# A change to a kernel

A Trainium2 kernel in raw Bass. Each change is traced through the code before it is run; then its result is given, and at the end why.

## The inputs

From the reference program:

~~~python
D_MODEL = 1024
BATCH = 1
SEQ = 512
DEPTH = 2
CHUNK = 64
N_MIXERS = 2
FOX_HEADS = 8
FOX_HEAD_DIM = D_MODEL // FOX_HEADS
Q_BLOCK = 128
RET_HEADS = 4
RET_QK_DIM = D_MODEL // RET_HEADS
RET_V_DIM = 2 * D_MODEL // RET_HEADS
D_FF = -(-8 * D_MODEL // (3 * 256)) * 256
ROPE_BASE = 10000.0
EPS = 1e-6
N_FOX_LAYERS = (DEPTH + 1) // 2
N_RET_LAYERS = DEPTH // 2
N_NSA_LAYERS = (DEPTH + N_MIXERS - 1) // N_MIXERS
N_DIFF_LAYERS = DEPTH // N_MIXERS
REL_BUCKETS = 32
REL_MAX_DIST = 128
N_BIAS_MAPS = 16
NSA_HEADS = 16
NSA_GROUPS = 4
NSA_HPG = NSA_HEADS // NSA_GROUPS
NSA_HEAD_DIM = D_MODEL // NSA_HEADS
NSA_WIDTH = NSA_HEADS * NSA_HEAD_DIM
NSA_KV = NSA_GROUPS * NSA_HEAD_DIM
CMP_BLOCK = 32
CMP_STRIDE = 16
CMP_HIDDEN = 2 * NSA_HEAD_DIM
SEL_BLOCK = 64
SEL_TOPK = 8
WINDOW = 512
NSA_QBLOCK = 64
NSA_SPLIT_SIZES = [NSA_WIDTH] + [NSA_KV] * 6 + [3 * NSA_HEADS, NSA_WIDTH]
NSA_IN = sum(NSA_SPLIT_SIZES)
DIFF_HEADS = 8
DIFF_HALF = D_MODEL // (2 * DIFF_HEADS)
def setup_inputs(seed=0):
    out = dict(first_inputs(seed))
    for name, value in second_inputs(seed + 1).items():
        if name != "x":
            out[name + "_2"] = value
    return out
def setup_inputs(seed=0):
    import zlib
    import numpy as np
    out = dict(_drawn_inputs(seed))
    spreads = {}
    factors = {}
    for name, (base, spread) in spreads.items():
        noise = np.random.default_rng([zlib.crc32(name.encode()), seed]).standard_normal(out[name].shape)
        drawn = base * np.exp(spread * noise) if base else spread * noise
        out[name] = __import__('jax').numpy.asarray(drawn.astype(out[name].dtype))
    for name, factor in factors.items():
        out[name] = (out[name] * factor).astype(out[name].dtype)
    return out
~~~

## The kernel

This version passes the check below. Parts that the changes do not touch are left out, as marked.

~~~python
import math
from contextlib import ExitStack
import numpy as np
import concourse.bass as bass
from concourse import mybir
F32 = mybir.dt.float32
F32R = mybir.dt.float32r
ACT = mybir.ActivationFunctionType
ALU = mybir.AluOpType
AX = mybir.AxisListType
S = 512
D = 1024
# ... lines 13 to 18 left out
RAW_SLOTS, HL_SLOTS = 4, 5
# ... lines 20 to 52 left out
def weight_chunks():
    chunks = []
    def block8(name, *cols):
        nk = 1024 // sum(n for _, n in cols)
        for r0 in range(0, D, nk * 128):
            chunks.append((name, r0, nk, cols))
# ... lines 59 to 102 left out
CHUNKS = weight_chunks()
class Tally:
# ... lines 105 to 113 left out
    def up(self, name, *keys, step=1):
        v = self.count.get(name, 0) + step
        self.count[name] = v
        for key in keys:
            self.value[name, key] = v
        self.newest[name.split("_")[0]] = (name, v)
        return self.sem(name), step
    def at(self, name, key):
        if self.counting:
            return self.sem(name), 0
        return self.sem(name), self.value[name, key]
# ... lines 125 to 140 left out
    def wait_ge(self, sem, value):
        if value and self.met.get(id(sem), 0) < value:
            self.met[id(sem)] = value
            self.do.wait_ge(sem, value)
# ... lines 145 to 148 left out
    for engine in ("pe", "act", "dve", "pool"):
# ... lines 150 to 152 left out
def memory(nc, ctx, I, C, out, scratch, kept):
    M = Memory()
    M.I, M.C, M.scratch = I, C, scratch
    M.kept = kept.rearrange("(t p) n -> p t n", p=128)
    M.x_rows = I["x"][0].rearrange("(t p) n -> p t n", p=128)
    M.out_rows = out[0].rearrange("(t p) n -> p t n", p=128)
    M.W = {
        "fox": I["fox_w_in"][0], "foxo": I["fox_w_out"][0], "ret": I["ret_w_in"][0], "reto": I["ret_w_out"][0],
        "ffi0": I["ffn_w_in"][0], "ffi1": I["ffn_w_in"][1], "ffo0": I["ffn_w_out"][0], "ffo1": I["ffn_w_out"][1],
        "nsa": I["nsa_w_in_2"][0], "nsao": I["nsa_w_out_2"][0], "diff": I["diff_w_in_2"][0], "diffo": I["diff_w_out_2"][0],
    }
    n = [0]
    def sb(stack, name, shape, dt=F32):
        n[0] += 1
        return stack.enter_context(nc.sbuf_tensor(f"{name}_{n[0]}", shape, dt))
    M.bank = [ctx.enter_context(nc.psum_tensor(f"bank{i}", [128, 512], F32)) for i in range(8)]
    with ExitStack() as stack:
        late_keys, late_values = sb(stack, "klx", [128, 4, S], F32R), sb(stack, "vcmp", [128, 4, 4, 64])
    M.X = sb(ctx, "x", [128, 4, D])
    M.HTh, M.HTl = sb(ctx, "hTh", [128, 8, S], F32R), sb(ctx, "hTl", [128, 8, S], F32R)
    M.ident = sb(ctx, "ident", [128, 128])
    M.xn = [sb(ctx, "xn", [128, D]) for _ in range(2)]
    M.raw = [sb(ctx, "raw", [128, 1024]) for _ in range(RAW_SLOTS)]
    M.hl = [(sb(ctx, "wh", [128, 1024], F32R), sb(ctx, "wl", [128, 1024], F32R)) for _ in range(HL_SLOTS)]
    M.smalls = sb(ctx, "smalls", [128, CELLS, 4])
    M.spare = [M.xn[k // 2][:, k % 2 * S:k % 2 * S + S] for k in range(4)]
    def norm_rows(stack):
        return sb(stack, "gain", [128, D]), sb(stack, "junk", [128, 512]), sb(stack, "cells", [128, 4, 8])
    M.norm = {}
# ... lines 182 to 199 left out
        M.ffn = [ffn()]
# ... lines 201 to 217 left out
    with ExitStack() as hold:
        a = M.nsa = Memory()
        a.Q0 = sb(hold, "qn", [128, 8, S], F32R)
        with ExitStack() as stack:
# ... lines 222 to 227 left out
            a.BT = [sb(stack, "bt", [128, 896]) for _ in range(2)]
# ... lines 229 to 259 left out
def chunk_views(M, n):
    _, _, nk, cols = CHUNKS[n]
    width = sum(k for _, k in cols)
# ... lines 263 to 269 left out
def turned(norm):
    def ready(k, t):
        for tt in (range(4) if t is None else (t,)):
            yield "act_ht", (norm, tt, k // 4)
            yield "dve_ht", (norm, tt, k // 4)
    return ready
def sp_program(sp, T, M):
    at, up = T.at, T.up
    def load_x(t):
        sp.do.dma_start(M.X[:, t, :], M.x_rows[:, t, :]).then_inc(*up(f"x{t}", "x", step=16))
    def load_weights(n):
        name, r0, nk, cols = CHUNKS[n]
        width = sum(k for _, k in cols)
# ... lines 283 to 287 left out
        for c0, k in cols:
# ... lines 289 to 313 left out
    at, up, I = T.at, T.up, M.I
# ... lines 315 to 331 left out
    at, up, f = T.at, T.up, M.fox
# ... lines 333 to 347 left out
    at, up, b = T.at, T.up, M.bias
# ... lines 349 to 356 left out
    at, up, r = T.at, T.up, M.ret
# ... lines 358 to 371 left out
                    *up("pool_rope", (w, n + 1), ("pair", c)))
                c += 1
    T.note("pool", "ret attention")
    T.note("pool", "ret gates")
    T.note("pool", "ret")
def pool_nsa(pool, T, M):
    at, up, a, I = T.at, T.up, M.nsa, M.I
    T.note("pool", "ffn1")
    T.note("pool", "nsa heads")
    stage_begins(pool, T, "ffn1")
    pool.do.dma_start(a.any[:, :], M.C["c_any"]).then_inc(*up("ldany", "any", step=16))
    pool.do.dma_start(M.kept, M.X[:, :, :]).then_inc(*up("stx", "kept", step=16))
    def load_bt(h):
        src = bass.AP(tensor=M.scratch.tensor, offset=M.scratch.offset + h * 1024, ap=[[1, 128], [1, 896]])
        pool.wait_ge(*at("ldscr", "scratch"))
        if h >= 2:
            pool.wait_ge(*at("act_exp", ("nsa", h - 2, 1, 3)))
        pool.do.dma_start(a.BT[h % 2][:, :], src).then_inc(*up(f"bt{h % 2}", h, step=16))
    def load_w1(n):
        src = I[f"nsa_cmp_w1_{n}_2"][0].rearrange("(t p) n -> p t n", p=128)
        for c in range(2):
            pool.do.dma_start(M.xn[c][:, :].rearrange("p (t n) -> p t n", t=8), src[:, 8 * c:8 * c + 8, :]).then_inc(
                *up(f"ldw1{n}", "w1", step=16))
    load_bt(0)
    for w in range(2):
        pool.do.memset(a.kvc[w][64:128, 0:4, 511:512], 0.0).then_inc(*up("pool_pad", (w, 0)))
        pool.wait_ge(*at("pool_pad", (w, 0)))
        pool.do.memset(a.kvc[w][:, 4, :], 0.0).then_inc(*up("pool_pad", (w, 1)))
        pool.wait_ge(*at("pool_pad", (w, 1)))
    for w, n in enumerate("kv"):
        pool.do.dma_start(a.per[:, w, :], I[f"nsa_cmp_pe_{n}_2"][0]).then_inc(*up("ldpe", "pe", step=16))
    for w, n in enumerate("kv"):
        for c in range(2):
            pool.do.dma_start(a.w2[:, w, c * 64:c * 64 + 64], I[f"nsa_cmp_w2_{n}_2"][0]).then_inc(*up("ldw2", "w2", step=16))
    pool.wait_ge(*at("stx", "kept"))
    pool.do.memset(a.vcmp[:, :, :, :], 0.0).then_inc(*up("pool_pad", "values"))
    pool.wait_ge(*at("pe_turned", ("n4", 2, 1)))
    pool.wait_ge(*at("pe_turned", ("n4", 3, 1)))
    load_w1("k")
    pool.wait_ge(*at("pe_cmp", ("hidden", 0)))
    load_w1("v")
    def weigh(n):
        h, br, i = n // 8, n // 4 % 2, n % 4
        buf, cell = a.rows[n % 6][:, 0:128 * (i + 1)], M.smalls[:, n % CELLS, 2:3]
        pool.wait_ge(*at("dve_gate", "any"))
        pool.wait_ge(*at("dve_recip", ("nsa", n)))
        pool.do.tensor_scalar(buf, buf, cell, a.gate[:, i, 3 * h + 1 + br:3 * h + 2 + br], ALU.mult, ALU.mult).then_inc(
            *up("pool_weigh", n))
# ... lines 420 to 432 stand in the diff
            pool.wait_ge(*at("pool_cmp", (h, "gate")))
            pool.do.tensor_tensor(x[:, :, 0:31], x[:, :, 0:31], y[:, :, 2:3].to_broadcast([128, 4, 31]), ALU.mult).then_inc(
                *up("pool_cmp", (h, "weighed")))
    def after(n):
        h, br, i = n // 8, n // 4 % 2, n % 4
        if br == 1 and i == 3 and h % 2:
            t = h // 2
            oh, ol = attended(M, t)
            pool.wait_ge(*at("act_o", t))
            pool.do.tensor_tensor(ol, a.prod[:, :], oh.bitcast(F32), ALU.subtract).then_inc(*up("pool_o", t))
    for n in range(128 + 6):
        if n < 128:
            scores(n)
        if 0 <= n - 1 < 128:
            weigh(n - 1)
        if 0 <= n - 6 < 128:
            after(n - 6)
    T.note("pool", "nsa attention")
def pool_residual(pool, T, M):
    stage_begins(pool, T, "nsa attention")
    for t in range(4):
        pool.do.dma_start(M.X[:, t, :], M.kept[:, t, :]).then_inc(*T.up(f"ldx{t}", "back", step=16))
def pool_diff(pool, T, M):
    at, up, d, I = T.at, T.up, M.diff, M.I
    T.note("pool", "nsa")
    stage_begins(pool, T, "nsa")
    for n, m in enumerate(("q1", "k1", "q2", "k2")):
        pool.do.dma_start(d.lq[:, n, :], I[f"diff_lambda_{m}_2"][0].partition_broadcast(128)).then_inc(*up("ldlq", "lq", step=16))
    pool.do.dma_start(d.subr[:, :], I["diff_subln_2"][0].rearrange("(t p) -> t p", p=128)).then_inc(*up("ldsub", "row", step=16))
    def load_bt(h):
        for m in range(2):
            k = 2 * h + m
            src = bass.AP(tensor=M.scratch.tensor, offset=M.scratch.offset + k * 1024 + 384, ap=[[1, 128], [1, 512]])
            if h >= 2:
                pool.wait_ge(*at("act_exp", ("diff", 4 * (h - 2) + 3, m)))
            pool.do.dma_start(d.BT[k % 4][:, :], src).then_inc(*up(f"btd{k % 4}", k, step=16))
    def weigh(n):
        i = n % 4
        b0, r0 = d.rows[n % 6][:, 0:128 * (i + 1)], M.smalls[:, 2 * n % CELLS, 2:3]
        r1 = M.smalls[:, (2 * n + 1) % CELLS, 2:3]
        if i < 3:
            pool.wait_ge(*at("dve_recip", ("diff", n, 0)))
            pool.do.tensor_scalar(b0, b0, r0, None, ALU.mult).then_inc(*up("pool_weigh", ("diff", n, 0)))
        pool.wait_ge(*at("dve_recip", ("diff", n, 1)))
        pool.wait_ge(*at("dve_lam", "lambda"))
        pool.do.tensor_scalar(r1, r1, d.lam[:, 4:5], None, ALU.mult).then_inc(*up("pool_weigh", ("diff", n, 1)))
    for n in range(32 + 1):
        if n == 0:
            load_bt(0)
        if n < 32 and n % 4 == 1 and n // 4 + 1 < 8:
            load_bt(n // 4 + 1)
        if n >= 1:
            weigh(n - 1)
    T.note("pool", "diff")
def halves(M):
    return lambda k: (M.HTh[:, k, :], M.HTl[:, k, :])
def pe_bank(pe, T, b):
    for name, key in pe.free[b]:
        pe.wait_ge(*T.at(name, key))
def pe_weights(pe, T, n):
    pe.wait_ge(*T.at("act_hi", n))
    pe.wait_ge(*T.at("dve_lo", n))
def pe_product(pe, T, M, tag, mode, rows, operand, ready, width, freed, late=None):
    banks = T.bank[tag] = pe.banks4()
    n_out = max(1, width // 128) if mode == "F" else 4
    if late:
        pe_late(pe, T, M, late)
    k0 = 0
    while k0 < rows:
        n = pe.use
        pe.use += 1
        wh, wl, nk = chunk_views(M, n)
        first, last = k0 == 0, k0 + nk == rows
        for o in range(n_out):
            b = banks[o]
            if first:
                pe_bank(pe, T, b)
            pe_weights(pe, T, n)
            for k in range(nk):
                for name, key in ready(k0 + k, None if mode == "F" else o):
                    pe.wait_ge(*T.at(name, key))
                h, l = operand(k0 + k)
                if mode == "F":
                    f1 = min(width, o * 128 + 128)
                    x, y = wh[:, k, o * 128:f1], wl[:, k, o * 128:f1]
                    dst, parts = M.bank[b][0:f1 - o * 128, :], [(x, h), (x, l), (y, h)]
                else:
                    dst, cols = M.bank[b][:, 0:width], slice(o * 128, o * 128 + 128)
                    parts = [(h[:, cols], wh[:, k, :]), (h[:, cols], wl[:, k, :]), (l[:, cols], wh[:, k, :])]
                for q, (x, y) in enumerate(parts):
                    stop = last and k == nk - 1 and q == 2
                    done = k == nk - 1 and q == 2 and o == n_out - 1
                    i = pe.do.matmul(dst, x, y, start=first and k == 0 and q == 0, stop=stop)
                    if stop or done:
                        i.then_inc(*T.up("pe_product", *[(tag, o)] * stop, *[("chunk", n)] * done))
# ... lines 528 to 534 stand in the diff
    pe.use += 4
    for o in range(4):
        c, cols = 0, slice(o * 128, o * 128 + 128)
        for tag, bs in zip(tags, banks):
            pe_bank(pe, T, bs[o])
            k0, each = 0, 4 // len(tags)
            for cc in range(each):
                n, wh, wl, nk = chunks[c]
                if c == 3 and late:
                    for t in late[1].get(o, ()):
# ... lines 545 to 554 stand in the diff
                                         stop=cc == each - 1 and end)
                        if end:
                            i.then_inc(*T.up("pe_product", *[(tag, o)] * (cc == each - 1), *[("chunk", n)] * (o == 3)))
                k0 += nk
                c += 1
        for tag, bs in zip(tags, banks):
            pe.free[bs[o]] = freed(tag, o)
        if closes:
            norm, lag = closes
            if o >= lag:
                pe_turn(pe, T, M, norm, o - lag)
def pe_by_half(pe, T, M, tag, ready, freed, late):
    banks = T.bank[tag] = pe.banks4()
    chunks = [(pe.use + c, *chunk_views(M, pe.use + c)) for c in range(2)]
    pe.use += 2
    for o in range(2):
        pe_bank(pe, T, banks[o])
    for half in range(2):
        cols = slice(half * 256, half * 256 + 256)
        for c, (n, wh, wl, nk) in enumerate(chunks):
            pe_weights(pe, T, n)
            for o in range(2):
                f = slice(o * 128, o * 128 + 128)
                for k in range(nk):
                    kk = c * nk + k
                    for t in (2 * half, 2 * half + 1):
                        for name, key in ready(kk, t):
                            pe.wait_ge(*T.at(name, key))
                    h, l = M.HTh[:, kk, cols], M.HTl[:, kk, cols]
                    for q, (x, y) in enumerate([(wh, h), (wh, l), (wl, h)]):
                        end = k == nk - 1 and q == 2
                        i = pe.do.matmul(M.bank[banks[o]][:, cols], x[:, k, f], y, start=half == 0 and kk == 0 and q == 0,
                                         stop=half == 1 and c == 1 and end, skip_group_check=True)
                        if end:
                            i.then_inc(*T.up("pe_product", *[(tag, o)] * (half == 1 and c == 1),
                                             *[("chunk", n)] * (half == 1 and o == 1)))
                if half == 1 and c == 1:
                    pe.free[banks[o]] = freed(o)
        if half == 0:
            pe_late(pe, T, M, late)
def pe_late(pe, T, M, late):
    norm, tiles = late
    for some in tiles.values():
        for t in some:
            pe_turn(pe, T, M, norm, t)
def pe_turn(pe, T, M, norm, t):
    b = M.xn[t % 2]
    for half in range(2):
# ... lines 603 to 623 left out
def pe_fox(pe, T, M):
    at, up, f, h_ = T.at, T.up, M.fox, halves(M)
    ready = turned("n0")
    pe.flip ^= 1
    pe_by_tile(pe, T, M, ["fox v0"], h_, ready, lambda tag, o: [("dve_out", (tag, o))], late=("n0", {1: (2,), 2: (3,)}))
    pe_product(pe, T, M, "fox f", "F", 8, h_, ready, 8, dve_frees("dve_f", "fox f"))
    pe_product(pe, T, M, "fox q0", "F", 8, h_, ready, 512, dve_frees("act_out", "fox q0"))
    pe_product(pe, T, M, "fox k0", "F", 8, h_, ready, 512, dve_frees("dve_out", "fox k0"))
    pe_product(pe, T, M, "fox q4", "F", 8, h_, ready, 512, dve_frees("act_out", "fox q4"))
    pe_product(pe, T, M, "fox k4", "F", 8, h_, ready, 512, dve_frees("dve_out", "fox k4"))
    pe_product(pe, T, M, "fox v1", "T", 8, h_, ready, 512, dve_frees("dve_out", "fox v1"))
# ... lines 635 to 682 left out
    pe_by_tile(pe, T, M, ["fox out1"], h_, o_ready, lambda tag, o: [("dve_x", (tag, o))], closes=("n1", 1))
    T.note("pe", "fox")
def pe_ffn(pe, T, M, i, late, closes):
    at, up, f, ready, h_ = T.at, T.up, M.ffn[i], turned(late[0]), halves(M)
    def gate(g):
        n, a, b = FFG[g][1], f"gate{i}{g}", f"up{i}{g}"
        if g == 0:
            pe_by_half(pe, T, M, a, ready, dve_frees("act_silu", a), late)
        else:
            pe_product(pe, T, M, a, "F", 8, h_, ready, n, dve_frees("act_silu", a))
        pe_product(pe, T, M, b, "F", 8, h_, ready, n, dve_frees("dve_up", b))
    def down(g):
        def operand(k):
# ... lines 696 to 699 left out
        if g == 5:
            pe_by_tile(pe, T, M, tags, operand, a_ready, lambda tag, o: [("dve_x", (tag, o))], closes=closes)
            return
        for tag in tags:
            pe_product(pe, T, M, tag, "T", FFG[g][1] // 128, operand, a_ready, 512, dve_frees("dve_x", tag))
# ... lines 705 to 720 left out
def pe_ret(pe, T, M):
    at, up, r, h_ = T.at, T.up, M.ret, halves(M)
    ready = turned("n2")
    pe.flip ^= 1
    pe_by_tile(pe, T, M, ["ret v0"], h_, ready, lambda tag, o: [("act_out", (tag, o))], late=("n2", {2: (3,)}))
    for half in range(2):
        for w in range(2):
            pe_product(pe, T, M, f"ret qk{half}{w}", "F", 8, h_, ready, 512,
                       lambda o: [("dve_rope", (w, half * 4 + o, "sin")), ("dve_rope", (w, half * 4 + o, "cos"))])
        pe_product(pe, T, M, f"ret v{1 + half}", "T", 8, h_, ready, 512, dve_frees("act_out", f"ret v{1 + half}"))
    pe_product(pe, T, M, "ret v3", "T", 8, h_, ready, 512, dve_frees("act_out", "ret v3"))
# ... lines 732 to 759 left out
    for h in range(4):
        pe_product(pe, T, M, f"ret g{h}", "T", 8, h_, ready, 512, dve_frees("act_silu", f"ret g{h}"))
# ... lines 762 to 773 left out
    def out_group(g):
        base = g % 2 * 4
        def operand(k):
# ... lines 777 to 780 left out
        if g == 3:
            pe_by_tile(pe, T, M, tags, operand, y_ready, lambda tag, o: [("dve_x", (tag, o))], closes=("n3", 1))
            return
        for tag in tags:
            pe_product(pe, T, M, tag, "T", 4, operand, y_ready, 512, dve_frees("dve_x", tag))
# ... lines 786 to 791 left out
def pe_nsa(pe, T, M):
    at, up, a, h_ = T.at, T.up, M.nsa, halves(M)
    ready = turned("n4")
    pe_by_tile(pe, T, M, ["nsa v"], h_, ready, lambda tag, o: [("dve_out", (tag, o))], late=("n4", {1: (2,), 2: (3,)}))
    pe_product(pe, T, M, "nsa c", "F", 8, h_, ready, 512, lambda o: [("act_kvc", o), ("dve_kvc", o)])
# ... lines 797 to 800 left out
        i = pe.do.transpose(M.bank[b][0:64, w * 32:w * 32 + 32], a.per[:, w, :], M.ident[0:32, 0:32])
    i.then_inc(*up("pe_cmp", "positions"))
    pe.free[b] = [("dve_pe", 1)]
    pe_product(pe, T, M, "nsa sw", "F", 8, h_, ready, 512, lambda o: [("act_k", o), ("dve_k", o)])
    def hidden(w):
        b = T.bank["nsa hidden", w] = pe.banks4()[0]
        pe_bank(pe, T, b)
        pe.wait_ge(*at(f"ldw1{'kv'[w]}", "w1"))
        pe.wait_ge(*at("dve_pe", 1))
        for o in (2 * w, 2 * w + 1):
            pe.wait_ge(*at("act_kvc", o))
            pe.wait_ge(*at("dve_kvc", o))
        pe.wait_ge(*at("pool_pad", (1, 1)))
        for t in range(16):
            i = pe.do.matmul(M.bank[b][:, 0:155].rearrange("p (g c) -> p g c", g=5),
                             M.xn[t // 8][:, t % 8 * 128:t % 8 * 128 + 128], a.kvc[w][:, :, 2 * t:2 * t + 481:16],
                             start=t == 0, stop=t == 15)
        i.then_inc(*up("pe_cmp", ("hidden", w)))
        pe.free[b] = [("act_hid", w)]
    hidden(0)
    pe_product(pe, T, M, "nsa gate", "F", 8, h_, ready, 48, dve_frees("act_gate", "nsa gate"))
    pe_product(pe, T, M, "nsa z0", "F", 8, h_, ready, 512, dve_frees("act_z", "nsa z0"))
    hidden(1)
    b = T.bank["nsa gates"] = pe.banks4()[0]
    pe_bank(pe, T, b)
    pe.wait_ge(*at("act_gate", ("nsa gate", 0)))
    for t in range(4):
        i = pe.do.transpose(M.bank[b][:, t * 48:t * 48 + 48], a.gtf[:, t * 128:t * 128 + 128], M.ident[0:48, 0:48])
    i.then_inc(*up("pe_cmp", "gates"))
    pe.free[b] = [("dve_gate", "copy")]
    b = T.bank["nsa keys"] = pe.banks4()[0]
    pe_bank(pe, T, b)
    for w in range(2):
        pe.wait_ge(*at("act_hid", w))
    pe.wait_ge(*at("ldw2", "w2"))
    pe.do.matmul(M.bank[b][:, 0:124], a.w2[:, 0, :], a.hid[:, 0, :], start=True, stop=True).then_inc(*up("pe_cmp", "keys"))
    pe.free[b] = [("act_kcmp", "hi"), ("dve_kcmp", "lo")]
    b = T.bank["nsa values"] = pe.banks4()[0]
    pe_bank(pe, T, b)
    for g in range(4):
        i = pe.do.matmul(M.bank[b][0:31, g * 64:g * 64 + 64], a.hid[:, 1, g * 31:g * 31 + 31], a.w2[:, 1, 0:64],
                         start=True, stop=True)
    i.then_inc(*up("pe_cmp", "values"))
    pe.free[b] = [("dve_vcmp", "values")]
    pe_product(pe, T, M, "nsa z4", "F", 8, h_, ready, 512, dve_frees("act_z", "nsa z4"))
    for base in (0, 4):
        pe_product(pe, T, M, f"nsa q{base}", "F", 8, h_, ready, 512,
                   lambda o: [("act_qhi", base + o), ("dve_qlo", base + o)])
# ... lines 849 to 856 stand in the diff
            qs = slice(i * 128, i * 128 + 128)
            pe.do.matmul(M.bank[3][:, qs], query(M, h)[:, qs], a.kcmp[:, :, :], start=True, stop=False)
            t = pe.do.matmul(M.bank[3][:, qs], query(M, h)[:, qs], a.kcml[:, :, :], start=False, stop=True)
        t.then_inc(*up("pe_cmp", ("scores", h)))
        pe.free[3] = [("dve_cmp", (h, "biased"))]
# ... lines 862 to 870 stand in the diff
        pe.do.matmul(M.bank[b][:, 0:L], query(M, h)[:, qs], a.k[br][:, g, 0:L], start=True, stop=False)
        pe.do.matmul(M.bank[b][:, 0:L], query(M, h)[:, qs], a.kl[br][:, g, 0:L], start=False, stop=True).then_inc(
            *up("pe_score", ("nsa", n)))
        pe.free[b] = [("dve_max", ("nsa", n))]
    def turn(n):
        h, br, i = n // 8, n // 4 % 2, n % 4
        b, buf = 4 + n % 2, a.rows[n % 6]
        pe_bank(pe, T, b)
        pe.wait_ge(*at("pool_weigh", n))
        for k in range(i + 1):
# ... lines 881 to 887 stand in the diff
                *up("pe_cmp", ("turned", h)))
            pe.free[3] = [("act_pc", h)]
    def after(n):
        h, br, i = n // 8, n // 4 % 2, n % 4
        g, par, t = h // 4, h % 2, h // 2
        rows, b = slice(64 * par, 64 * par + 64), 6 + t % 2
        if br == 0 and i == 0:
            pe_bank(pe, T, b)
            pe.wait_ge(*at("dve_out", ("nsa v", 3)))
        pe.wait_ge(*at("dve_pt" if i == 3 else "act_pt", ("nsa", n)))
        for j in range(i + 1):
            m = pe.do.matmul(M.bank[b][rows, i * 128:i * 128 + 128], a.V[:, j, br * 256 + g * 64:br * 256 + g * 64 + 64],
                             a.pT[n % 6][:, j, :], start=br == 0 and i == 0 and j == 0, stop=False, skip_group_check=True)
        m.then_inc(*up("pe_pv", ("nsa", n)))
        if br == 1 and i == 3:
            pe.wait_ge(*at("act_pc", h))
            pe.wait_ge(*at("dve_vcmp", "values"))
            for k in range(4):
                m = pe.do.matmul(M.bank[b][rows, k * 128:k * 128 + 128], a.vcmp[:, k, g, :], a.pcT[:, :], start=False, stop=k == 3,
                                 skip_group_check=True)
            m.then_inc(*up("pe_pv", ("nsa head", h)))
            if par == 1:
                pe.free[b] = [("dve_o", t)]
    for p in range(0, 128 + 6, 2):
        for n in (p, p + 1):
            if n < 128:
                scores(n)
        for n in (p - 4, p - 3):
            if 0 <= n < 128:
                turn(n)
        if p >= 8 and p % 4 == 0:
            for n in range(p - 8, p - 4):
                after(n)
    T.note("pe", "nsa attention")
    def o_operand(k):
        return attended(M, k)
    def o_ready(k, t):
        return [("act_o", k), ("pool_o", k)]
    pe_product(pe, T, M, "post0 0", "T", 8, o_operand, o_ready, 512, lambda o: [("act_sum", ("post0", o, 0)), ("dve_y", ("post0", o, 0))])
    pe_by_tile(pe, T, M, ["post0 1"], o_operand, o_ready, lambda tag, o: [("act_sum", ("post0", o, 1)), ("dve_y", ("post0", o, 1))],
               closes=("n5", 2))
    T.note("pe", "nsa")
def pe_diff(pe, T, M):
    at, up, d, h_ = T.at, T.up, M.diff, halves(M)
    ready = turned("n5")
    pe.flip ^= 1
    pe_by_tile(pe, T, M, ["diff v0"], h_, ready, lambda tag, o: [("dve_out", (tag, o))], late=("n5", {1: (2,), 2: (3,)}))
    pe_product(pe, T, M, "diff v1", "T", 8, h_, ready, 512, dve_frees("dve_out", "diff v1"))
# ... lines 936 to 940 left out
    for base in (0, 4):
        pe_product(pe, T, M, f"diff z{base}", "F", 8, h_, ready, 512, dve_frees("act_z", f"diff z{base}"))
    for base in (0, 4):
        pe_product(pe, T, M, f"diff q{base}", "F", 8, h_, ready, 512, dve_frees("act_out", f"diff q{base}"))
        pe_product(pe, T, M, f"diff k{base}", "F", 8, h_, ready, 512, dve_frees("dve_out", f"diff k{base}"))
# ... lines 946 to 997 left out
    pe_by_tile(pe, T, M, ["post1 1"], h_, o_ready, lambda tag, o: [("act_sum", ("post1", o, 1)), ("dve_y", ("post1", o, 1))])
def act_split(act, T, M):
# ... lines 1000 to 1003 left out
    _, _, nk, cols = CHUNKS[n]
    m = nk * sum(k for _, k in cols)
# ... lines 1006 to 1013 left out
def act_product(act, T, M, chunks, n_out=0, take=None):
# ... lines 1015 to 1019 left out
def act_by_tile(act, T, M, take=None, late=None):
    for o in range(4):
        if late:
            for t in late[1].get(o, ()):
                act_turn(act, T, M, late[0], t)
# ... lines 1025 to 1032 left out
def act_squares(act, T, M, norm, t, half, src, name, key):
# ... lines 1034 to 1036 left out
    act.wait_ge(*T.at(name, key))
# ... lines 1038 to 1083 left out
def act_fox(act, T, M):
    at, up, f = T.at, T.up, M.fox
    act_by_tile(act, T, M, late=("n0", {1: (2,), 2: (3,)}))
# ... lines 1087 to 1137 left out
def act_ffn(act, T, M, i, late):
    at, up, f = T.at, T.up, M.ffn[i]
# ... lines 1140 to 1156 left out
    for t in late[1]:
        act_turn(act, T, M, late[0], t)
# ... lines 1159 to 1197 left out
def act_ret(act, T, M):
    at, up, r = T.at, T.up, M.ret
# ... lines 1200 to 1207 left out
    act_by_tile(act, T, M, take_v(0), late=("n2", {2: (3,)}))
# ... lines 1209 to 1256 left out
def act_nsa(act, T, M):
    at, up, a = T.at, T.up, M.nsa
    bank = T.bank
    act_by_tile(act, T, M, late=("n4", {1: (2,), 2: (3,)}))
# ... lines 1261 to 1270 left out
            own = slice(64 * g2, 64 * g2 + 64)
            act.do.activation(dst[own, 2 * (o % 2) + g2, :], M.bank[bank["nsa sw"][o]][own, :], ACT.Copy).then_inc(
                *up("act_k", (o, g2), o))
    def take_z(base):
        def take(o):
            act.wait_ge(*at("pe_product", (f"nsa z{base}", o)))
            if base:
                act.wait_ge(*at("dve_pe", 1))
                act.wait_ge(*at("pe_cmp", "values"))
                act.wait_ge(*at("pe_cmp", "gates"))
            act.do.activation(a.Z[:, base + o, :], M.bank[bank[f"nsa z{base}"][o]][:, :], ACT.Silu).then_inc(*up("act_z", (f"nsa z{base}", o)))
        return take
    def take_gate(o):
        act.wait_ge(*at("pe_product", ("nsa gate", 0)))
        act.do.activation(a.gtf, M.bank[bank["nsa gate"][0]][0:48, :], ACT.Sigmoid).then_inc(*up("act_gate", ("nsa gate", 0)))
    def hidden(w):
        act.wait_ge(*at("pe_cmp", ("hidden", w)))
        act.wait_ge(*at("dve_pev", w))
        act.do.activation(a.hid[:, w, :], M.bank[bank["nsa hidden", w]][:, 0:124], ACT.Silu, bias=a.pev[:, w:w + 1]).then_inc(*up("act_hid", w))
    def take_q(base):
        def take(o):
            t, b = base + o, o % 2
            r = 64 * (t // 2 % 2)
            hi = M.xn[0][:, b * S:b * S + S]
            act.wait_ge(*at("pe_product", (f"nsa q{base}", o)))
            act.wait_ge(*at("pe_cmp", ("hidden", 1)))
            if t >= 2:
                act.wait_ge(*at("act_q", t - 2))
                act.wait_ge(*at("dve_q", t - 2))
                act.wait_ge(*at("dve_qlo", t - 2))
            act.do.activation(hi.bitcast(F32R), M.bank[bank[f"nsa q{base}"][o]][:, :], ACT.Copy, scale=0.125).then_inc(*up("act_qhi", t))
            act.wait_ge(*at("act_qhi", t))
            for par in range(2):
                act.do.activation(query(M, 2 * t + par)[r:r + 64, :], hi[64 * par:64 * par + 64, :], ACT.Copy).then_inc(*up("act_q", t))
        return take
    act_product(act, T, M, 4, 4, take_c)
    act_product(act, T, M, 4, 4, take_sw)
    hidden(0)
    act_product(act, T, M, 1, 1, take_gate)
    act_product(act, T, M, 4, 4, take_z(0))
    hidden(1)
    act.wait_ge(*at("pe_cmp", "keys"))
    act.do.activation(a.kcmp[:, :, 0:31], M.bank[bank["nsa keys"]][:, 0:124].rearrange("p (g c) -> p g c", g=4), ACT.Copy).then_inc(
        *up("act_kcmp", "hi"))
    act_product(act, T, M, 4, 4, take_z(4))
    act_product(act, T, M, 4, 4, take_q(0))
    act_product(act, T, M, 4, 4, take_q(4))
    T.note("act", "nsa heads")
# ... lines 1319 to 1325 stand in the diff
        act.wait_ge(*at("dve_max", ("nsa", n)))
        act.do.activation(buf, buf, ACT.Exp, bias=mx, scale=-1.0, accum_out=sm).then_inc(*up("act_exp", ("nsa", n), ("nsa", h, br, i)))
    def turned_out(n):
        h, br, i = n // 8, n // 4 % 2, n % 4
        if i < 3:
            act.wait_ge(*at("pe_pt", ("nsa", n)))
            if n >= 6:
# ... lines 1333 to 1339 stand in the diff
            act.do.activation(a.pcT[:, :], M.bank[3][:, 0:128], ACT.Copy).then_inc(*up("act_pc", h))
    def after(n):
        h, br, i = n // 8, n // 4 % 2, n % 4
        if br == 1 and i == 3 and h % 2:
            act.wait_ge(*at("dve_o", h // 2))
            act.do.activation(attended(M, h // 2)[0], a.prod[:, :], ACT.Copy).then_inc(*up("act_o", h // 2))
    for n in range(128 + 6):
        if n < 128:
            exp(n)
        if 0 <= n - 4 < 128:
            turned_out(n - 4)
        if 0 <= n - 6 < 128:
            after(n - 6)
    T.note("act", "nsa attention")
    stage_begins(act, T, "nsa attention")
    def take_post(half):
        banks = T.bank[f"post0 {half}"]
        def take(o):
            act_squares(act, T, M, "post0", o, half, M.bank[banks[o]][:, :], "pe_product", (f"post0 {half}", o))
            if half:
                act_between(act, T, M, "post0", "n5", o)
        return take
    act_product(act, T, M, 4, 4, take_post(0))
    act_by_tile(act, T, M, take_post(1))
    T.note("act", "nsa")
def act_diff(act, T, M):
    at, up, d = T.at, T.up, M.diff
    bank = T.bank
    act_by_tile(act, T, M, late=("n5", {1: (2,), 2: (3,)}))
    act_product(act, T, M, 4)
    stage_begins(act, T, "nsa")
    act.wait_ge(*at("dve_lam", "dots"))
    act.do.activation(d.lam[:, 2:4], d.lam[:, 0:2], ACT.Exp).then_inc(*up("act_lam", "exp"))
    def take_z(base):
        def take(o):
            act.wait_ge(*at("pe_product", (f"diff z{base}", o)))
            act.do.activation(d.Z[:, base + o, :], M.bank[bank[f"diff z{base}"][o]][:, :], ACT.Silu).then_inc(*up("act_z", (f"diff z{base}", o)))
        return take
    def take_q(base):
        def take(o):
            act.wait_ge(*at("pe_product", (f"diff q{base}", o)))
            act.do.activation(d.qT[:, base + o, :], M.bank[bank[f"diff q{base}"][o]][:, :], ACT.Copy, scale=0.125).then_inc(
                *up("act_out", (f"diff q{base}", o)))
        return take
    for base in (0, 4):
        act_product(act, T, M, 4, 4, take_z(base))
    for base in (0, 4):
        act_product(act, T, M, 4, 4, take_q(base))
# ... lines 1388 to 1436 left out
def dve_split(dve, T, M):
# ... lines 1438 to 1441 left out
    _, _, nk, cols = CHUNKS[n]
    m = nk * sum(k for _, k in cols)
    wh, wl = M.hl[n % HL_SLOTS]
    dve.wait_ge(*T.at("act_hi", n))
    dve.do.tensor_tensor(wl[:, 0:m], M.raw[n % RAW_SLOTS][:, 0:m], wh[:, 0:m].bitcast(F32), ALU.subtract).then_inc(*T.up("dve_lo", n))
# ... lines 1447 to 1450 left out
def dve_product(dve, T, M, chunks, n_out=0, take=None):
# ... lines 1452 to 1456 left out
def dve_by_tile(dve, T, M, take=None, late=None):
    for o in range(4):
        if late:
            for t in late[1].get(o, ()):
                dve_turn(dve, T, M, late[0], t)
# ... lines 1462 to 1547 left out
def dve_fox(dve, T, M):
    at, up, f = T.at, T.up, M.fox
# ... lines 1550 to 1572 left out
    dve_by_tile(dve, T, M, take_v(0), late=("n0", {1: (2,), 2: (3,)}))
# ... lines 1574 to 1639 left out
def dve_ffn(dve, T, M, i, late):
    at, up, f = T.at, T.up, M.ffn[i]
# ... lines 1642 to 1655 left out
    for t in late[1]:
        dve_turn(dve, T, M, late[0], t)
# ... lines 1658 to 1712 left out
def dve_ret(dve, T, M):
    at, up, r = T.at, T.up, M.ret
# ... lines 1715 to 1732 left out
    dve_by_tile(dve, T, M, late=("n2", {2: (3,)}))
# ... lines 1734 to 1749 left out
    def normalise(h, i):
        m = h * 4 + i
        mean, var, (v, y, a, o, nm) = r.mv[:, m, 0:1], r.mv[:, m, 1:2], (r.cell[:, c, m:m + 1] for c in range(5))
        key = (h, i)
        dve.wait_ge(*at("pe_pv", ("ret", h, i)))
        dve.do.bn_stats(r.bst[:, m, :], M.bank[4 + i][:, :]).then_inc(*up("dve_ycell", (key, "stats")))
        dve.wait_ge(*at("dve_ycell", (key, "stats")))
        dve.do.bn_aggr(r.mv[:, m, :], r.bst[:, m, :]).then_inc(*up("dve_ycell", (key, "mean")))
        dve.wait_ge(*at("dve_ycell", (key, "mean")))
        dve.do.tensor_scalar(v, var, 1.0, EPS, ALU.mult, ALU.add).then_inc(*up("dve_ycell", (h, i, "v")))
        dve.wait_ge(*at("act_yroot", (h, i)))
        dve.do.reciprocal(y, a).then_inc(*up("dve_ycell", (key, "y")))
        dve.wait_ge(*at("dve_ycell", (key, "y")))
        dve.do.tensor_tensor(a, y, y, ALU.mult).then_inc(*up("dve_ycell", (key, "yy")))
        dve.wait_ge(*at("dve_ycell", (key, "yy")))
        dve.do.scalar_tensor_tensor(out=a, in0=a, scalar=-0.5, in1=v, op0=ALU.mult, op1=ALU.mult).then_inc(*up("dve_ycell", (key, "half")))
        dve.wait_ge(*at("dve_ycell", (key, "half")))
        dve.do.scalar_tensor_tensor(out=o, in0=a, scalar=1.5, in1=y, op0=ALU.add, op1=ALU.mult).then_inc(*up("dve_ycell", (key, "o")))
        dve.wait_ge(*at("dve_ycell", (key, "o")))
# ... lines 1769 to 1805 left out
def dve_nsa(dve, T, M):
    at, up, a, bank = T.at, T.up, M.nsa, T.bank
# ... lines 1808 to 1830 left out
    def take_q(base):
        def take(o):
            t, b = base + o, o % 2
            r = 64 * (t // 2 % 2)
            hi, lo = (x[:, b * S:b * S + S] for x in M.xn)
            dve.wait_ge(*at("act_qhi", t))
            if t >= 2:
                dve.wait_ge(*at("dve_q", t - 2))
            dve.do.scalar_tensor_tensor(out=lo, in0=M.bank[bank[f"nsa q{base}"][o]][:, :], scalar=0.125, in1=hi, op0=ALU.mult,
                                        op1=ALU.subtract).then_inc(*up("dve_qlo", t))
            dve.wait_ge(*at("dve_qlo", t))
            for par in range(2):
                dve.do.tensor_copy(query(M, 2 * t + par)[64 - r:128 - r, :], lo[64 * par:64 * par + 64, :]).then_inc(*up("dve_q", t))
        return take
    dve_by_tile(dve, T, M, take_v, late=("n4", {1: (2,), 2: (3,)}))
    dve_product(dve, T, M, 4, 4, take_c)
    dve.wait_ge(*at("pe_cmp", "positions"))
    dve.wait_ge(*at("pool_pad", (1, 1)))
    for w in range(2):
        src = M.bank[bank["nsa positions"]][0:64, w * 32:w * 32 + 32]
        dve.do.tensor_copy(a.kvc[w][0:64, 4, 0:32], src).then_inc(*up("dve_pe", w))
        dve.do.tensor_copy(a.kvc[w][64:128, 4, 0:31], src[:, 1:32]).then_inc(*up("dve_pe", w))
    dve_product(dve, T, M, 4, 4, take_sw)
    pev(0)
    dve_product(dve, T, M, 1)
    dve_product(dve, T, M, 4)
    pev(1)
    dve.wait_ge(*at("pe_cmp", "gates"))
    dve.do.tensor_copy(a.gate[:, :, :], M.bank[bank["nsa gates"]][:, 0:192].rearrange("p (t n) -> p t n", t=4)).then_inc(*up("dve_gate", "copy"))
    dve.wait_ge(*at("dve_gate", "copy"))
    dve.wait_ge(*at("ldany", "any"))
    dve.do.tensor_tensor(a.gate[:, :, 0:48:3], a.gate[:, :, 0:48:3], a.any[:, :].unsqueeze(2).to_broadcast([128, 4, 16]),
                         ALU.mult).then_inc(*up("dve_gate", "any"))
    for x in (a.kcmp, a.kcml):
        dve.do.memset(x[:, :, 31:32].bitcast(F32), 0.0).then_inc(*up("dve_kcmp", "nought"))
    dve.wait_ge(*at("act_kcmp", "hi"))
    dve.do.tensor_tensor(a.kcml[:, :, 0:31], M.bank[bank["nsa keys"]][:, 0:124].rearrange("p (g c) -> p g c", g=4),
                         a.kcmp[:, :, 0:31].bitcast(F32), ALU.subtract).then_inc(*up("dve_kcmp", "lo"))
    dve.wait_ge(*at("pe_cmp", "values"))
    dve.wait_ge(*at("pool_pad", "values"))
    for k in range(4):
        dve.do.tensor_copy(a.vcmp[32 * k:32 * k + 31, k, :, :], M.bank[bank["nsa values"]][0:31, 0:256].rearrange("p (g n) -> p g n", g=4)).then_inc(
            *up("dve_vcmp", "values"))
    dve_product(dve, T, M, 4)
    dve_product(dve, T, M, 4, 4, take_q(0))
    dve_product(dve, T, M, 4, 4, take_q(4))
    T.note("dve", "nsa heads")
    stage_begins(dve, T, "nsa heads")
    for x in a.sc:
        dve.do.memset(x[:, :, 31:32], 0.0).then_inc(*up("dve_cmp", "nought"))
# ... lines 1881 to 1887 stand in the diff
            if h >= 2:
                dve.wait_ge(*at("pe_cmp", ("turned", h - 2)))
            dve.do.tensor_tensor(x, M.bank[3][:, :].rearrange("p (i g c) -> p i g c", i=4, g=4)[:, :, h // 4, 0:31], bias,
# ... lines 1891 to 1897 stand in the diff
            dve.do.reciprocal(y[:, :, 2], y[:, :, 1]).then_inc(*up("dve_cmp", (h, "recip")))
        dve.wait_ge(*at("pe_score", ("nsa", n)))
        if n >= 6:
            dve.wait_ge(*at("pe_pt", ("nsa", n - 6)))
        if n >= CELLS:
            dve.wait_ge(*at("pool_weigh", n - CELLS))
        dve.do.tensor_tensor_reduce(a.rows[n % 6][:, 0:L], M.bank[n % 3][:, 0:L], lag_bias(a.BT[h % 2], 896, 511 + 128 * i, L),
                                    -1.0, BIG, ALU.add, ALU.min, M.smalls[:, n % CELLS, 0:1]).then_inc(*up("dve_max", ("nsa", n)))
    def total(n):
        dve.wait_ge(*at("act_exp", ("nsa", n)))
        dve.do.reciprocal(M.smalls[:, n % CELLS, 2:3], M.smalls[:, n % CELLS, 1:2]).then_inc(*up("dve_recip", ("nsa", n)))
    def turned_out(n):
        if n % 4 == 3:
            dve.wait_ge(*at("pe_pt", ("nsa", n)))
            if n >= 6:
                dve.wait_ge(*at("pe_pv", ("nsa", n - 6)))
            dve.do.tensor_copy(a.pT[n % 6][:, :, :], M.bank[4 + n % 2][:, :].rearrange("p (k c) -> p k c", k=4)).then_inc(
                *up("dve_pt", ("nsa", n)))
    def after(n):
        h, br, i = n // 8, n // 4 % 2, n % 4
        if br == 1 and i == 3 and h % 2:
            t = h // 2
            dve.wait_ge(*at("pe_pv", ("nsa head", h)))
            dve.wait_ge(*at("act_z", (f"nsa z{t // 4 * 4}", t % 4)))
            if t:
                dve.wait_ge(*at("pool_o", t - 1))
            dve.do.tensor_tensor(a.prod[:, :], M.bank[6 + t % 2][:, :], a.Z[:, t, :], ALU.mult).then_inc(*up("dve_o", t))
    for n in range(128 + 6):
        if n < 128:
            largest(n)
        if 0 <= n - 1 < 128:
            total(n - 1)
        if 0 <= n - 4 < 128:
            turned_out(n - 4)
        if 0 <= n - 6 < 128:
            after(n - 6)
    T.note("dve", "nsa attention")
    dve.x = ["back"] * 4
    stage_begins(dve, T, "nsa attention")
    def first(o):
        dve_post(dve, T, M, "post0", 0, o)
    def second(o):
        dve_post(dve, T, M, "post0", 1, o)
        dve_between(dve, T, M, "post0", "n5", o)
    dve_product(dve, T, M, 4, 4, first)
    dve_by_tile(dve, T, M, second)
    T.note("dve", "nsa")
def dve_diff(dve, T, M):
    at, up, d, bank = T.at, T.up, M.diff, T.bank
    def take_v(half):
        def take(o):
            stage_begins(dve, T, "nsa")
# ... lines 1950 to 1958 left out
    dve_by_tile(dve, T, M, take_v(0), late=("n5", {1: (2,), 2: (3,)}))
# ... lines 1960 to 2064 left out
        M = memory(nc, ctx, I, C, out, scratch, kept)
        T = Tally(nc, ctx)
# ... lines 2067 to 2084 left out
    arrays, I, C = {}, {}, {}
# ... lines 2086 to 2088 left out
        I[name] = nc.dram_tensor(f"in_{name}", a.shape, mybir.dt.from_np(a.dtype), kind="ExternalInput").ap()
# ... lines 2090 to 2098 left out
~~~

## The check

Each version is built for the chip and then run in the instruction-level simulator with its race detector on. The run must end, and the outputs must be finite and agree with the reference within bounds. A version can fail by a data race, a semaphore race, a deadlock, NaN or inf, wrong values, a read of memory that it has not written, or a refusal by the build. The simulator fills memory that was never written with NaN and refuses most reads of bytes that still belong to an earlier tile.

## Change 1, to the kernel above

~~~diff
--- before.py
+++ after.py
@@ -420,13 +420,13 @@
     def scores(n):
         h, br, i = n // 8, n // 4 % 2, n % 4
         x, y = a.sc[h % 2], a.scs[h % 2]
-        if br == 0 and i == 0:
+        if br == 0 and i == 2:
             pool.wait_ge(*at("dve_cmp", (h, "max")))
             pool.do.tensor_tensor(x[:, :, 0:31], x[:, :, 0:31], y[:, :, 0:1].to_broadcast([128, 4, 31]), ALU.subtract).then_inc(
                 *up("pool_cmp", (h, "less")))
         if br == 0 and i == 1 and h + 1 < 16:
             load_bt(h + 1)
-        if br == 0 and i == 2:
+        if br == 1 and i == 0:
             pool.wait_ge(*at("dve_gate", "any"))
             pool.wait_ge(*at("dve_cmp", (h, "recip")))
             pool.do.tensor_tensor(y[:, :, 2], y[:, :, 2], a.gate[:, :, 3 * h], ALU.mult).then_inc(*up("pool_cmp", (h, "gate")))
@@ -528,7 +528,7 @@
             if last:
                 pe.free[b] = freed(o)
         k0 += nk
-def pe_by_tile(pe, T, M, tags, operand, ready, freed, late=None, closes=None):
+def pe_by_tile(pe, T, M, tags, operand, ready, freed, late=None, closes=None, mode="T"):
     banks = [pe.banks4() for _ in tags]
     T.bank.update(zip(tags, banks))
     chunks = [(pe.use + c, *chunk_views(M, pe.use + c)) for c in range(4)]
@@ -545,10 +545,13 @@
                         pe_turn(pe, T, M, late[0], t)
                 pe_weights(pe, T, n)
                 for k in range(nk):
-                    for name, key in ready(k0 + k, o):
+                    for name, key in ready(k0 + k, o if mode == "T" else None):
                         pe.wait_ge(*T.at(name, key))
                     h, l = operand(k0 + k)
-                    parts = [(h[:, cols], wh[:, k, :]), (h[:, cols], wl[:, k, :]), (l[:, cols], wh[:, k, :])]
+                    if mode == "F":
+                        parts = [(wh[:, k, cols], h), (wh[:, k, cols], l), (wl[:, k, cols], h)]
+                    else:
+                        parts = [(h[:, cols], wh[:, k, :]), (h[:, cols], wl[:, k, :]), (l[:, cols], wh[:, k, :])]
                     for q, (x, y) in enumerate(parts):
                         end = k == nk - 1 and q == 2
                         i = pe.do.matmul(M.bank[bs[o]][:, :], x, y, start=cc == 0 and k == 0 and q == 0,
@@ -849,8 +852,6 @@
     T.note("pe", "nsa heads")
     def cmp_scores(h):
         pe_bank(pe, T, 3)
-        pe.wait_ge(*at("act_q", h // 2))
-        pe.wait_ge(*at("dve_q", h // 2))
         pe.wait_ge(*at("act_kcmp", "hi"))
         pe.wait_ge(*at("dve_kcmp", "lo"))
         for i in range(4):
@@ -862,9 +863,11 @@
     def scores(n):
         h, br, i = n // 8, n // 4 % 2, n % 4
         g, b, L = h // 4, n % 3, 128 * (i + 1)
-        if br == 0 and i == 0:
+        if br == 0 and i == 2:
             cmp_scores(h)
         pe_bank(pe, T, b)
+        pe.wait_ge(*at("act_q", h // 2))
+        pe.wait_ge(*at("dve_q", h // 2))
         pe.wait_ge(*at("act_k", 2 * br + g // 2))
         pe.wait_ge(*at("dve_k", 2 * br + g // 2))
         qs = slice(i * 128, i * 128 + 128)
@@ -881,7 +884,7 @@
             t = pe.do.transpose(M.bank[b][:, k * 128:k * 128 + 128], buf[:, k * 128:k * 128 + 128], M.ident[:, :])
         t.then_inc(*up("pe_pt", ("nsa", n)))
         pe.free[b] = [("dve_pt" if i == 3 else "act_pt", ("nsa", n))]
-        if br == 0 and i == 2:
+        if br == 1 and i == 0:
             pe_bank(pe, T, 3)
             pe.wait_ge(*at("pool_cmp", (h, "weighed")))
             pe.do.transpose(M.bank[3][:, 0:128], a.sc[h % 2][:, :, :].rearrange("p i c -> p (i c)"), M.ident[:, :]).then_inc(
@@ -1319,7 +1322,7 @@
     stage_begins(act, T, "nsa heads")
     def exp(n):
         h, br, i = n // 8, n // 4 % 2, n % 4
-        if br == 0 and i == 0:
+        if br == 0 and i == 2:
             act.wait_ge(*at("pool_cmp", (h, "less")))
             act.do.activation(a.sc[h % 2][:, :, 0:31], a.sc[h % 2][:, :, 0:31], ACT.Exp).then_inc(*up("act_cmp", h))
         buf, mx, sm = a.rows[n % 6][:, 0:128 * (i + 1)], M.smalls[:, n % CELLS, 0:1], M.smalls[:, n % CELLS, 1:2]
@@ -1333,7 +1336,7 @@
                 act.wait_ge(*at("pe_pv", ("nsa", n - 6)))
             act.do.activation(a.pT[n % 6][:, 0:i + 1, :], M.bank[4 + n % 2][:, 0:128 * (i + 1)].rearrange("p (k c) -> p k c", k=i + 1),
                               ACT.Copy).then_inc(*up("act_pt", ("nsa", n)))
-        if br == 0 and i == 2:
+        if br == 1 and i == 0:
             act.wait_ge(*at("pe_cmp", ("turned", h)))
             if h:
                 act.wait_ge(*at("pe_pv", ("nsa head", h - 1)))
@@ -1881,7 +1884,7 @@
     def largest(n):
         h, br, i = n // 8, n // 4 % 2, n % 4
         L, x, y = 128 * (i + 1), a.sc[h % 2][:, :, 0:31], a.scs[h % 2]
-        if br == 0 and i == 0:
+        if br == 0 and i == 2:
             bias = bass.AP(tensor=a.BT[h % 2][:, :].tensor, offset=480, ap=[[896, 128], [128, 4], [-16, 31]])
             dve.wait_ge(*at("pe_cmp", ("scores", h)))
             dve.wait_ge(*at(f"bt{h % 2}", h))
@@ -1891,7 +1894,7 @@
                                  ALU.add).then_inc(*up("dve_cmp", (h, "biased")))
             dve.wait_ge(*at("dve_cmp", (h, "biased")))
             dve.do.tensor_reduce(y[:, :, 0], x, AX.X, ALU.max).then_inc(*up("dve_cmp", (h, "max")))
-        if br == 0 and i == 2:
+        if br == 1 and i == 0:
             dve.wait_ge(*at("act_cmp", h))
             dve.do.tensor_reduce(y[:, :, 1], x, AX.X, ALU.add).then_inc(*up("dve_cmp", (h, "sum")))
             dve.wait_ge(*at("dve_cmp", (h, "sum")))
~~~

### Trace

1. The hunks, in order.
- Pool `scores`: the "less" subtraction moves from n = 8h to 8h+2. The gate and weighing block moves from 8h+2 to 8h+4 (`br == 1 and i == 0`). `load_bt(h + 1)` stays at 8h+1.
- `pe_by_tile`: new parameter `mode="T"`, an "F" operand form, and `ready` given `None` under "F".
- `cmp_scores`: loses the waits on `act_q` and `dve_q`.
- PE `scores`: `cmp_scores(h)` (bank 3, semaphore `pe_cmp`) moves to 8h+2, and the two query waits are now made for every n.
- PE `turn`: the transpose of `a.sc` into bank 3 moves to 8h+4.
- ACT `exp`: the compressed Exp moves to 8h+2. ACT `turned_out`: the `a.pcT` copy moves to 8h+4.
- DVE `largest`: the bias block, which holds the waits on `pe_cmp`, `bt{h % 2}` and `turned`, moves to 8h+2. The sum and reciprocal block moves to 8h+4.

2. `pe_by_tile`: does any call reach the "F" branch? The printed calls ("fox v0", "fox out1", "ret v0", "nsa v", "post0 1", "diff v0", "post1 1", and those in `down` and `out_group`) pass no `mode`. With "T", `o if mode == "T" else None` gives `o` and `parts` is the old list. Nothing changes there.

3. Query waits: does `cmp_scores` read a query before it is written? At n = 8h, `scores` executes `pe.wait_ge(*at("act_q", h // 2))` and the `dve_q` wait before its first matmul. `cmp_scores(h)` comes at 8h+2 on the same engine, so both waits have already passed for that head. `kcmp` and `kcml` keep their own waits. This closes.

4. Bank 3: can the next head overwrite it too early? PE runs `scores(p)`, `scores(p+1)`, `turn(p-4)`, `turn(p-3)`. For h = 0, scores go in at p = 2 and `turn(4)` runs at p = 8. `cmp_scores(1)` comes at p = 10. The free lists alternate `dve_cmp (h,"biased")` and `act_pc h`, and `pe_bank(pe, T, 3)` waits on each. For h = 15, `cmp_scores` is at p = 122 and `turn(124)` at p = 128, inside the range to 134.

5. Does the new order make a cycle? Chain for h = 0:
- PE `cmp_scores(0)` at p = 2, then DVE `largest(2)` "max", then Pool `scores(2)` "less", then ACT `exp(2)`.
- DVE `largest(4)` waits on `act_cmp`, then gives "recip" to Pool `scores(4)`, whose "weighed" feeds PE `turn(4)` at p = 8.
- ACT `turned_out(4)` at its n = 8 waits on `turned`.
- PE `after(7)` at p = 12 waits on `act_pc 0`, and its `act_pt 6` comes from ACT n = 10. That needs `exp(10)`, hence `cmp_scores(1)` at p = 10, which PE has already issued.
A middle head, h = 5: scores at p = 42, transpose at p = 48, `after(47)` at p = 52, while `pe_pv ("nsa head", 4)` comes at p = 44, before ACT n = 48 waits on it. At the end, ACT n = 128 runs `turned_out(124)` and PE p = 132 runs `after(127)`. No cycle.

6. `a.sc` and `a.scs` reuse: head h+2 writes `x` only after `at("pe_cmp", ("turned", h - 2))` in its own numbering, and that block moved as a whole. The sum still waits on `act_cmp`, and Pool's weighing on "recip". `a.pcT` is overwritten only after `pe_pv ("nsa head", h - 1)`. Closed by those waits.

7. `a.BT`: who orders its readers after the DMA? The writer is Pool's `pool.do.dma_start(a.BT[h % 2][:, :], src).then_inc(*up(f"bt{h % 2}", h, step=16))`. The waiter in this stage is DVE's `dve.wait_ge(*at(f"bt{h % 2}", h))`, inside the block now guarded by `br == 0 and i == 2`. But `largest(n)` also reads the buffer for every n: `dve.do.tensor_tensor_reduce(..., lag_bias(a.BT[h % 2], 896, 511 + 128 * i, L), ...)`. Previously the wait stood at i = 0, ahead of all eight reads. Now the reads at n = 8h and 8h+1 precede it.

8. Do the other waits before the n = 8 read supply the order? For h = 1, `load_bt(1)` is issued by Pool at n = 1 and fills `BT[1]`. `largest(8)` waits on `pe_score 8`, on `pe_pt 2`, and, if 8 reaches `CELLS`, on `pool_weigh 8 - CELLS`.
- `pe_score 8` depends on queries, keys and a freed bank.
- `pe_pt 2` depends on `pool_weigh 2`, which Pool issues after the DMA start. Pool waits on `dve_gate` and `dve_recip` there, never on `bt1`.
- The ACT steps wait on DVE, PE and Pool counters only.
So a path exists to the issue of the DMA but none to its completion. The Trainium skill on DMA says that the completion semaphore, at its full increment, is the ordering an author has; issuing the DMA earlier gives none.

9. Does the same hold later? For h = 2, `load_bt(2)` at Pool n = 9 waits on `act_exp ("nsa", 0, 1, 3)`, which protects the old contents of `BT[0]` from overwriting. The new contents are read at n = 16 and n = 17, while `bt0` is awaited at n = 18. For h = 15, reads at 120 and 121 precede the wait at 122. For h = 0 the load was issued long before, and lines left out before the loop could conceivably order it; heads 1 to 15 do not depend on that, since their loads are issued inside the printed loop.

10. Would values or unwritten memory show first? Load 1 is issued about seven trips before its read, so the bytes have probably landed and the numbers would then be right. The write by DMA and the read by DVE remain unordered on every schedule, which is what a race detector reports. For h = 1 late data would mean unwritten bytes, but the time gap makes that less likely.

11. Weighing: the moves on PE, ACT and Pool close, and no deadlock appears. The moved block carried away the only printed wait on `bt{h % 2}` that covered the i = 0 and i = 1 reads. The forecast is a data race on `a.BT` between Pool's bias DMA and DVE's `tensor_tensor_reduce`, at the latest at n = 8, and at n = 0 if no left-out line orders the first load.

Verdict before the run: it fails with a data race (chance of passing: 4 in 100).

### Result

The version failed with a data race.

~~~text
RaceCondition: Single-core race (core 0)
READ(bt_95) without proper synchronization with prior op WRITE(bt_95) that updates s_bt1 to 16, but this READ only waited on s_bt1 >= 0. The prior op is SDMA packets on SWDGE queue 0 (qPoolDynamic) engines 0,1,2,3,4,5,6,7,8,9,10,11,12,13,14,15 (#27 on engine 0).
Prior Instruction I-18690 :  PL DMACopy out=[dt.float32@bt_95_set:[[896, 128], [1, 896]]] in=[dt.float32@bias_by_lag_set+1024:[[1, 128], [1, 896]]] queue=qPoolDynamic mode=Copy oob_is_err=True cce_op=AluOpType.bypass single_packet=False ant_dge_precooked=False  update:S[s_bt1]+=16
Current Instruction I-16828 : DVE TENSOR_TENSOR_REDUCE_ADD_MIN wait:S[s_pe_score]>=57 out=[dt.float32@xn_8_set:[[1024, 128], [1, 128]], dt.float32@smalls_23_set+32:[[48, 128], [1, 1]]] in=[dt.float32@bank2_set:[[512, 128], [1, 128]], dt.float32@bt_95_set+511:[[896, 128], [-1, 128]], 300000000000000000000000000000000000000, -1] isa_opcode=174 verify=True op_name=TENSOR_TENSOR_REDUCE_ADD_MIN rd1_en=True subdim=0 shape=CustomDveShape.TTSS imm2=0.0 row=1 perf_max=0 stateful=False 
~~~

## Trying a fix

Steps 7 and 8 found it: `bt_95` is `BT[1]`, the DMA's increment is 16 on `s_bt1`, and `bank2`, 128 columns and `smalls` offset 32 fit n = 8. A repair can put the `bt` wait before every head's first read.

~~~diff
--- before.py
+++ after.py
@@ -1885,8 +1885,8 @@
         h, br, i = n // 8, n // 4 % 2, n % 4
         L, x, y = 128 * (i + 1), a.sc[h % 2][:, :, 0:31], a.scs[h % 2]
+        dve.wait_ge(*at(f"bt{h % 2}", h))
         if br == 0 and i == 2:
             bias = bass.AP(tensor=a.BT[h % 2][:, :].tensor, offset=480, ap=[[896, 128], [128, 4], [-16, 31]])
             dve.wait_ge(*at("pe_cmp", ("scores", h)))
-            dve.wait_ge(*at(f"bt{h % 2}", h))
             if h >= 2:
                 dve.wait_ge(*at("pe_cmp", ("turned", h - 2)))
~~~

DVE now awaits the bias load at i = 0, before both the score reads and the later compressed bias read. The wrapper drops repeated waits. Pool issues `load_bt(h + 1)` at 8h+1 and needs only `act_exp` of 8h-1, so DVE at 8h+8 closes no cycle. The moved wait adds no storage. The remaining risk is a second fault among the moved compressed blocks, though their printed waits on `a.sc`, bank 3 and `a.pcT` still close. Chance of passing: 93 in 100.

The patched version passed the check.

The run confirms the moved wait and bears out the forecast that the remaining moves close. The patched version was not run on a chip. The patch cures the fault and gives up no part of the change: at i = 0 the reduce needs the bias anyway. The forecast's "needs only `act_exp` of 8h-1" is false for head 1: there `load_bt` makes no `act_exp` wait.

## Why change 1 failed

The deciding rule is the Trainium skill's on DMA: only the full completion increment says that the data has landed. Before the change, the wait in the `br == 0 and i == 0` block stood ahead of every read of `a.BT[h % 2]` for that head. A chip could read unloaded or old bias in the failing version; whether it would at this distance is not run.

The trace in hindsight. Steps 7 and 8 decided it: the first separated the moved wait from the unmoved reduce, the second the DMA's issue from its completion. One detail of step 5 is wrong: `after(7)` has i = 3 and waits on `dve_pt` for n = 7; the wait on `act_pt` for n = 6 is that of `after(6)` in the same trip, p = 12. Its finding of no cycle stands. Step 9's doubt about head 0 rested on left-out lines; the message names a later pair and does not say whether, or by what, the read at n = 0 was ordered. The conclusions of steps 3 to 6, on queries, bank 3, cycles and `a.sc`, are supported by the patched version, which keeps those moves and passed.

To carry over. When a block guarded by a loop index moves to a later trip, list each wait inside it and check whether reads or writes outside the block that now come before it relied on that wait, for a DMA's completion or for an engine's work, its own included, and have nothing else that orders them.
